# A change to a kernel

A Trainium2 kernel in raw Bass. Each change is traced through the code before it is run; then its result is given, and at the end why.

## The inputs

From the reference program:

~~~python
D_MODEL = 1024
BATCH = 1
SEQ = 256
DEPTH = 2
GRID_W = 64
CTX_LEN = 256
HEAD_DIM = 64
A_HEADS = 8
A_KV_HEADS = 2
A_GROUP = A_HEADS // A_KV_HEADS
B_HEADS = 4
C_GROUPS = 4
C_GROUP_DIM = 64
C_WIDTH = C_GROUPS * C_GROUP_DIM
POOL_WINDOWS = (2, 4, 8, 16)
NA_WIN_ROWS = 8
NA_WIN_COLS = 16
Q_BLOCK = 128
ROPE_THETA = 10000.0
AXIS_ROPE_DIM = HEAD_DIM // 2
N_BRANCHES = 3
D_FF = 2816
N_EXPERTS = 8
TOP_K = 2
D_FF_EXPERT = 3584
N_DENSE_LAYERS = (DEPTH + 1) // 2
N_MOE_LAYERS = DEPTH // 2
EPS = 1e-6
A_Q = A_HEADS * HEAD_DIM
A_KV = A_KV_HEADS * HEAD_DIM
B_W = B_HEADS * HEAD_DIM
IN_SPLITS = (A_Q, A_KV, A_KV, B_W, B_W, B_W, C_WIDTH, N_BRANCHES * D_MODEL)
IN_COLS = sum(IN_SPLITS)
kernel_name = "hybrid_parallel_gqa_natten_pool_moe_diffusion"
_drawn_inputs = setup_inputs
def setup_inputs(seed: int = 0) -> dict:
    key = jax.random.key(seed)
    ks = jax.random.split(key, 32)
    f32 = jnp.float32
    D = D_MODEL
    def nrm(k, shape, scale):
        return jax.random.normal(k, shape, f32) * scale
    return {
        "x": nrm(ks[0], (BATCH, SEQ, D), 1.0),
        "c": nrm(ks[1], (BATCH, D), 1.0),
        "ctx": nrm(ks[2], (BATCH, CTX_LEN, D), 1.0),
        "c_ctx": nrm(ks[3], (D,), 1.0),
        "w_mod": nrm(ks[4], (DEPTH, D, 6 * D), 0.5 * D ** -0.5),
        "b_mod": nrm(ks[5], (DEPTH, 6 * D), 0.02),
        "norm1_g": 1.0 + nrm(ks[6], (DEPTH, D), 0.02),
        "norm2_g": 1.0 + nrm(ks[7], (DEPTH, D), 0.02),
        "w_in": nrm(ks[8], (DEPTH, D, IN_COLS), D ** -0.5),
        "q_norm_g": 1.0 + nrm(ks[9], (DEPTH, HEAD_DIM), 0.02),
        "k_norm_g": 1.0 + nrm(ks[10], (DEPTH, HEAD_DIM), 0.02),
        "na_rel_bias": nrm(ks[11], (DEPTH, B_HEADS, 2 * NA_WIN_ROWS - 1, 2 * NA_WIN_COLS - 1), 0.5),
        "pool_w": nrm(ks[12], (DEPTH, C_GROUPS, C_GROUP_DIM, C_GROUP_DIM), C_GROUP_DIM ** -0.5),
        "pool_scale": 1.0 + nrm(ks[13], (DEPTH, C_WIDTH), 0.1),
        "w_branch_a": nrm(ks[14], (DEPTH, A_Q, D), A_Q ** -0.5),
        "w_branch_b": nrm(ks[15], (DEPTH, B_W, D), B_W ** -0.5),
        "w_branch_c": nrm(ks[16], (DEPTH, C_WIDTH, D), C_WIDTH ** -0.5),
        "w_out": nrm(ks[17], (DEPTH, D, D), D ** -0.5),
        "ffn_w1": nrm(ks[18], (N_DENSE_LAYERS, D, D_FF), D ** -0.5),
        "ffn_w3": nrm(ks[19], (N_DENSE_LAYERS, D, D_FF), D ** -0.5),
        "ffn_w2": nrm(ks[20], (N_DENSE_LAYERS, D_FF, D), D_FF ** -0.5),
        "router_w": nrm(ks[21], (N_MOE_LAYERS, D, N_EXPERTS), D ** -0.5),
        "router_b": nrm(ks[22], (N_MOE_LAYERS, N_EXPERTS), 0.01),
        "moe_w1": nrm(ks[23], (N_MOE_LAYERS, N_EXPERTS, D, D_FF_EXPERT), D ** -0.5),
        "moe_w3": nrm(ks[24], (N_MOE_LAYERS, N_EXPERTS, D, D_FF_EXPERT), D ** -0.5),
        "moe_w2": nrm(ks[25], (N_MOE_LAYERS, N_EXPERTS, D_FF_EXPERT, D), D_FF_EXPERT ** -0.5),
        "final_g": 1.0 + nrm(ks[26], (D,), 0.02),
    }
def setup_inputs(seed=0):
    import zlib
    import numpy as np
    out = dict(_drawn_inputs(seed))
    spreads = {}
    factors = {'norm1_g': 7.039,
     'norm2_g': 3.814,
     'q_norm_g': 8.0,
     'k_norm_g': 8.0,
     'na_rel_bias': 5.724,
     'router_b': 4.63,
     'final_g': 2.79}
    for name, (base, spread) in spreads.items():
        noise = np.random.default_rng([zlib.crc32(name.encode()), seed]).standard_normal(out[name].shape)
        drawn = base * np.exp(spread * noise) if base else spread * noise
        out[name] = __import__('jax').numpy.asarray(drawn.astype(out[name].dtype))
    for name, factor in factors.items():
        out[name] = (out[name] * factor).astype(out[name].dtype)
    return out
~~~

## The kernel

This version passes the check below. Parts that the changes do not touch are left out, as marked.

~~~python
from contextlib import ExitStack
import numpy as np
import concourse.bass as bass
from concourse import mybir
F32 = mybir.dt.float32
F32R = mybir.dt.float32r
I32 = mybir.dt.int32
ALU = mybir.AluOpType
ACT = mybir.ActivationFunctionType
AX = mybir.AxisListType.X
P = 128
D = 1024
DC = D // P
S = 256
T = 2 * S
CTX, LAT = 0, 1
DEPTH = 2
HD = 64
GRID_W = 64
# ... lines 20 to 26 left out
SLOTS = 96
PASSES = -(-S // SLOTS)
EPS = 1e-6
SLAB = 2048
RING = 3
# ... lines 32 to 41 left out
VEC_COLS = {}
_at = 0
for _name, _n in (("bmod", 48), ("g1", DC), ("g2", DC), ("gq", 1), ("gk", 1), ("pscale", 2)):
    for _l in range(DEPTH):
        VEC_COLS[_name, _l] = (_at, _at + _n)
        _at += _n
for _name, _n in (("final", DC), ("cond", 2 * DC), ("rw", DC * N_EXPERTS), ("rb", N_EXPERTS)):
    VEC_COLS[_name] = (_at, _at + _n)
# ... lines 50 to 55 left out
def attention_pairs(layer):
    streams = (LAT, CTX) if layer == 0 else (LAT,)
    return [(b, j, s) for b, n in (("A", 4), ("B", 2)) for j in range(n) for s in streams]
def attention_steps(layer):
    return [(p, t) for p, (_, _, stream) in enumerate(attention_pairs(layer))
            for t in range(2 if stream == LAT else 1)]
# ... lines 62 to 73 stand in the diff
    slabs, fills = [], []
    def mod(i):
        if i not in MOD_AT_START and i not in OUT_OF_RING:
            slabs.extend([("mod", 2 * i), ("mod", 2 * i + 1)])
        if i % 2 == 0:
            fills.append(("mod", i // 2))
    def turned_mod(g):
        fills.append(("turned_mod", g))
# ... lines 82 to 92 left out
    for layer in range(DEPTH):
# ... lines 94 to 101 left out
        fills.append(("kb", layer))
# ... lines 103 to 105 left out
        fills.extend(("in", layer, ("u", m)) for m in range(layer, 2))
        steps = len(attention_steps(layer))
        def scores(n):
            if n < steps:
# ... lines 110 to 121 stand in the diff
        for j in range(4):
            slabs.extend(("in", layer, W_IN_GATE + 4 * b + j) for b in range(3))
            fills.extend(("gate", layer, j, b, m) for b in range(3) for m in range(2))
            slabs.append(("proj", layer, j))
            fills.extend(("proj", layer, j, b, m) for b in range(3) for m in range(2))
        for j in range(4):
            slabs.append(("out", layer, j))
# ... lines 129 to 143 left out
SLABS, FILLS = schedule()
# ... lines 145 to 149 left out
    if key in OWN_PLACE or IN_TURN.index(key) < 2:
# ... lines 151 to 154 left out
SHARED.sort(key=SPLITS.get)
def last_fill(slab):
    kind = slab[0]
    if kind == "in":
        _, layer, s = slab
# ... lines 160 to 191 left out
HALF_PHASES = PHASES // 2
PAIRS = N_EXPERTS // 2
def build(nc, a):
    with ExitStack() as ctx:
        base = -(-nc.sbuf_base // 32) * 32
        def at(name, kb, shape, dt=F32):
            return nc.alloc_sbuf_tensor_at(name, shape, dt, offset=base + -(-int(kb * 1024) // 32) * 32)
        def sem(name):
            return ctx.enter_context(nc.semaphore(name))
# ... lines 201 to 232 left out
        QK_SQ = at("QK_SQ", 164, [P, 5, T])
        SQ_SUM = at("SQ_SUM", 176, [P, T])
        SQ = at("SQ", 180, [P, T])
        TMP = at("TMP", 184, [P, 2, T])
# ... lines 237 to 242 stand in the diff
        small = {}
        for name, n in (("cond", 34 * DC), ("modrow", 512), ("mod0", 96), ("mod1", 96), ("scale1", 2 * DC), ("scale2", 2 * DC),
                        ("rms", 4), ("rrms", 4), ("qks", 40), ("qkr", 40), ("gq8", 1),
                        ("sqrt", 1), ("mx", 48), ("nm", 48), ("rs", 48), ("ri", 48), ("t1", S)):
            kb = -(-kb * 1024 // 32) * 32 / 1024
            small[name] = at(f"s_{name}", kb, [P, n])
            kb += n * 4 / 1024
        assert kb <= 207, kb
        late_kb = [56, 64, 88, 96, 104] + [8 * ((len(SLABS) + i) % RING) for i in range(RING)] + [24, 32, 40, 48, 72, 80]
# ... lines 252 to 258 left out
        GE = at("GE", 166, [P, 2, 3, P])
# ... lines 260 to 287 left out
        MOD = [small["mod0"], small["mod1"]]
        def mod_vec(layer, part, chunk, stream):
            col = (part * DC + chunk) * 2 + (1 - stream)
# ... lines 291 to 296 left out
        pool_in = [sem(f"pool_in{l}") for l in range(DEPTH)]
# ... lines 298 to 300 left out
        bcast_ready = {k: sem(f"bcast_ready{i}") for i, k in enumerate(((0, 1), (0, 2), (1, 1), (1, 2)))}
        hi_ready, lo_pool, lo_dve = sem("hi_ready"), sem("lo_pool"), sem("lo_dve")
        h_hi_ready, h_lo_ready = ({k: sem(f"{n}{k[0]}{k[1]}") for k in ((0, 1), (0, 2), (1, 1))}
                                  for n in ("h_hi_ready", "h_lo_ready"))
        hid_hi_ready, hid_lo_ready = sem("hid_hi_ready"), sem("hid_lo_ready")
# ... lines 306 to 311 stand in the diff
        norms = [(0, 1), (0, 2), (1, 1), (1, 2)]
        sq_ready = {k: sem(f"sq_ready{i}") for i, k in enumerate(norms)}
        sq_summed = {k: sem(f"sq_summed{i}") for i, k in enumerate(norms)}
        stat_ready, final_rms, final_rrms = sem("stat_ready"), sem("final_rms"), sem("final_rrms")
        rrms_ready = {k: sem(f"rrms_ready{i}") for i, k in enumerate(norms)}
        tmp_ready = {k: sem(f"tmp_ready{i}") for i, k in enumerate(norms)}
        h_ready = {k: sem(f"h_ready{i}") for i, k in enumerate(norms)}
# ... lines 319 to 352 left out
        def wait_full(eng, key):
            n = FILLS[key]
            eng.wait_ge(full[n % BANKS], n // BANKS + 1)
        def wait_taken(eng, key):
            n = FILLS[key]
            eng.wait_ge(free[n % BANKS], n // BANKS + 1)
        def wait_mod(eng, i):
            if i % 2:
                wait_full(eng, ("mod", i // 2))
# ... lines 362 to 384 left out
        def root_col(layer, j, g, stream):
            tiles, first = (4, 2 * stream) if layer == 0 else (2, 0)
# ... lines 387 to 398 left out
        down = [bank[2], bank[3]]
# ... lines 400 to 423 left out
        def _(sp):
            def slab_source(key):
# ... lines 426 to 434 left out
                _, part, i = key
# ... lines 436 to 438 left out
            def load_slab(n, key):
                if n >= RING:
                    before = order[n - RING]
                    if is_split(before):
                        wait_parts(sp, before)
                    else:
                        wait_mod(sp, before[1] // 2)
                dst = ring[n % RING].rearrange("p k n -> p (k n)")[:, 0:slab_size(key)]
                sp.dma_start(dst, slab_source(key)).then_inc(slab_in[n % RING], 16)
            order = list(SLABS)
            def start_mod(i):
                for n in (2 * i, 2 * i + 1):
# ... lines 451 to 464 stand in the diff
            sp.dma_start(CONST[:], a["consts"]).then_inc(consts_in, 16)
            start_mod(1)
            start_mod(2)
            load_slab(0, order[0])
            start_mod(3)
            for n in range(1, len(order)):
# ... lines 471 to 485 stand in the diff
                if kind == "up":
                    src, row, n = a["moe_up"], (4 * g + i) * P, GROUPS * 4 * P
                else:
                    src, row, n = a["moe_w2"], (2 * g + i) * P, GROUPS * 2 * P
                sp.dma_start(moe_slab[k % MOE_RING][:].rearrange("p k n -> p (k n)"),
# ... lines 491 to 494 left out
            def expert_rest(e, i):
                for k in range(MOE_RING, N_EXPERT_SLABS):
                    wait_slab_used(sp, k - MOE_RING, i)
# ... lines 498 to 503 left out
            wait_taken(sp, ("proj", 1, 3, 2, 1))
            for k in range(5):
                stream_load(k)
            for k in range(RING):
                wait_parts(sp, ("out", 1, 4 - RING + k))
                stream_load(5 + k)
            wait_full(sp, ("out", 1, 3, 1))
            for k in range(5 + RING, MOE_RING):
                stream_load(k)
            for k in range(MOE_RING, len(STREAM)):
                sp.wait_ge(slab_used, k - MOE_RING + 1)
# ... lines 515 to 518 left out
            def final(again):
                for c in (0, 6, 2, 4):
                    if c in LAST_CHUNKS:
                        sp.wait_ge(out_pool, 2 * again + 2)
                    else:
                        sp.wait_ge(out_ready, 6 * again + c + 2)
                    sp.dma_start(a["out"][:, S * c:S * (c + 2)], OUT[:, c:c + 2, :].rearrange("p k n -> p (k n)"))\
                        .then_inc(out_done, 16)
                if again:
                    sp.wait_ge(out_done, 16 * DC)
            most = most_tokens(sp)
            final(0)
            overflow_steps(sp, most, overflow, lambda: [sp.sem_inc(s, 16 * ROUNDS) for s in moe_in], final)
            sp.wait_ge(out_done, 16 * DC // 2)
        @block.gpsimd
        def _(pool):
# ... lines 535 to 538 left out
            def h_low_parts(key):
                for c in range(DC):
                    pool.wait_ge(h_hi_ready[key], c + 1)
                    nc.gpsimd.tensor_tensor(H_LO[:, c, :], H_NEW[:, c % 4, :], H_HI[:, c, :].bitcast(F32),
                                            ALU.subtract).then_inc(h_lo_ready[key], 1)
# ... lines 544 to 587 left out
        def _(pe):
# ... lines 589 to 621 left out
            def mod(i):
                key, second = ("mod", i // 2), i % 2
                out = acc(key) if second else fill(key)
                if i in MOD_AT_START:
                    w = start_slab[2 * i:2 * i + 2]
                    pe.wait_ge(start_in[i], 32)
                elif i in OUT_OF_RING:
                    n = OUT_OF_RING.index(i)
                    w = side_slab[2 * (n % 2):2 * (n % 2) + 2]
                    pe.wait_ge(side_in[n % 2], 32 * (n // 2 + 1))
                else:
                    w = [slab(("mod", 2 * i + n))[0] for n in range(2)]
                for k in range(DC):
                    at = 34 * k + 2 - 2 * second
                    for n in range(2):
                        q = 2 * n + k % 2
                        ins = mm(out[32 * q:32 * q + 32, 0:256], small["cond"][:, at:at + 32], w[n][:, k, :],
                                 start=k < 2 and not second, stop=k >= DC - 2 and second == 1)
                if second:
                    filled(ins, key)
                else:
                    ins.then_inc(first_pair_made, 1)
            def turned_mod(g):
# ... lines 645 to 729 left out
            def qk_stat(layer):
                tq = 4 if layer == 0 else 2
                out = fill(("qkstat", layer))
                for j in range(5):
                    pe.wait_ge(qk_sq[layer], j + 1)
                    for t in range(tq if j < 4 else 4):
                        col = 2 * (j * tq + t)
# ... lines 737 to 739 left out
            def k_bcast(layer):
# ... lines 741 to 743 left out
                for t in range(4):
                    col = 2 * (4 * tq + t)
# ... lines 746 to 750 left out
            def rope(layer, chunks):
                for j in chunks:
# ... lines 753 to 755 left out
                    else:
                        wait_taken(pe, ("kb", layer))
# ... lines 758 to 764 left out
            def attention(layer):
                pairs, steps = attention_pairs(layer), attention_steps(layer)
                c_lat = lat_col(layer)
                def scores(n):
# ... lines 769 to 772 left out
                    q, keys, _ = place(branch, j)
# ... lines 774 to 807 left out
                def values(p, n):
                    branch, j, stream = pairs[p]
                    cols = place(branch, j)[2]
                    pe.wait_ge(turned_out[layer], 2 * n + 2)
                    if p == 0:
                        for name in (("av", 0), ("av", 1), ("bv", 0), ("bv", 1)):
                            wait_taken(pe, ("in", layer, name))
                    else:
                        pe.wait_ge(y_ready[layer], p)
                    tiles = 4 if stream == LAT else 2
                    for t in range(tiles):
                        for g in range(2):
                            ins = mm(pv_bank[HD * g:HD * g + HD, 0:S], V[:, t, cols[g]:cols[g] + HD],
                                     PT[:, (2 * p + g) % 4, t, :], start=t == 0, stop=t == tiles - 1)
# ... lines 822 to 834 stand in the diff
                        values(last_step(layer, n - 1), n - 1)
                values(len(pairs) - 1, len(steps) - 1)
            def pooling(layer):
# ... lines 838 to 902 left out
            def feed_forward():
                done = 0
                for part, n in enumerate(PART_CHUNKS):
                    for s in range(n // 2):
                        for name in ("w1", "w3"):
                            w = slab((name, part, s))
                            keys = [(name, part, s, m) for m in range(2)]
# ... lines 910 to 983 left out
            def gather_phase(j, out, experts=2):
                n = experts * SLOTS
                for c in range(2):
                    col = P * (2 * j + c)
# ... lines 988 to 1024 left out
            def down_slab(n, i, w, made):
                g = n % GROUPS
                pe.wait_ge(ge_ready, made)
                for kk in range(2):
                    k = 2 * i + kk
                    rows = [GE[:, n % 2, t, 32 * k:32 * k + 32] for t in range(3)]
# ... lines 1031 to 1034 left out
            def scatter_quarter(n, out):
                for c in range(2):
                    col = P * (2 * n + c)
# ... lines 1038 to 1040 left out
            def stream():
# ... lines 1042 to 1051 left out
                for n in range(STEPS):
                    e, g = divmod(n, GROUPS)
                    rows = HALF_PHASES * (e // 2) if g == 0 and e % 2 == 0 else None
# ... lines 1055 to 1082 left out
            def expert(e, i, again):
# ... lines 1084 to 1093 left out
                for g in range(GROUPS):
                    rows = HALF_PHASES * (i - PAIRS) if g == 0 else None
# ... lines 1096 to 1159 left out
        def _(act):
            af = nc.scalar.activation
# ... lines 1162 to 1184 left out
            def norm(key, lo, hi):
# ... lines 1186 to 1195 left out
                scale = small["scale1" if w == 1 else "scale2"]
# ... lines 1197 to 1203 left out
                for c in range(DC):
# ... lines 1205 to 1208 left out
                    for n, stream in enumerate((CTX, LAT) if lo == 0 else (LAT,)):
                        col = 2 * c + (1 - stream)
                        af(dst[:, S * stream:S * stream + S], TMP[:, c % 2, S * n:S * n + S], ACT.Identity,
                           scale=scale[:, col:col + 1], bias=mod_vec(layer, part, c, stream))\
# ... lines 1213 to 1219 left out
            def in_proj(layer):
# ... lines 1221 to 1235 left out
                for m in range(2):
                    key = ("in", layer, ("bq", m))
                    wait_full(act, key)
                    af(BQ[:, m, 0:nq], acc(key)[:, 0:nq], ACT.Copy, scale=HD ** -0.5).then_inc(freed(key), 1)
# ... lines 1240 to 1244 left out
                for m in range(2):
                    key = ("in", layer, ("bk", m))
                    wait_full(act, key)
                    af(BK[:, m, :], acc(key)[:], ACT.Copy).then_inc(freed(key), 1)
# ... lines 1249 to 1259 left out
            def attention(layer):
                pairs, steps = attention_pairs(layer), attention_steps(layer)
                def exps(n):
# ... lines 1263 to 1267 left out
                    for g in range(2):
                        key = ("score", layer, n, g)
                        for qt in (t,) if stream == LAT else range(2):
                            lo, hi = (0, T) if stream == LAT else (S * qt, S * qt + S)
                            col = 4 * p + 2 * qt + g
                            root = root_col(layer, j, g, stream) + 2 * qt
                            scale = small["qkr"][:, root:root + 1] if branch == "A" else 1.0
# ... lines 1275 to 1277 left out
                def turned_copy(n):
                    p, t = steps[n]
                    for g in range(2):
# ... lines 1281 to 1289 left out
                        af(dst, src, ACT.Copy).then_inc(turned_out[layer], 1)
                def result(p):
                    branch, j, stream = pairs[p]
                    chunk = j if branch == "A" else 4 + j
                    col = lat_col(layer) if stream == LAT else 0
                    act.wait_ge(pv_full[layer], p + 1)
                    af(Y[:, chunk, col:col + S], pv_bank[:, 0:S], ACT.Copy).then_inc(y_ready[layer], 1)
# ... lines 1297 to 1299 left out
                for n in range(len(steps)):
                    if n + 1 < len(steps):
                        exps(n + 1)
                    if ended(n - 2) is not None:
                        result(ended(n - 2))
# ... lines 1305 to 1312 stand in the diff
                result(len(pairs) - 1)
            def pooling(layer):
                nq = S * len(streams_of(layer))
                for p in range(2):
                    key = ("pool", layer, p)
                    wait_full(act, key)
                    af(DT[:, p, 0:nq], acc(key)[:, 0:nq], ACT.Copy).then_inc(freed(key), 1)
# ... lines 1320 to 1325 left out
            def merge(layer):
# ... lines 1327 to 1330 left out
                for k in range(0, DC, 2):
                    af(Y_HI[:, k:k + 2, 0:nq], Y[:, k:k + 2, 0:nq], ACT.Copy).then_inc(y_hi_ready[layer], 1)
                def m_rounded(j):
                    for m in range(2):
                        wait_taken(act, ("proj", layer, j, 2, m))
                        af(M_HI[:, 2 * j + m, 0:nq], M[:, m, 0:nq], ACT.Copy).then_inc(m_hi_ready[layer], 1)
                for j in range(4):
                    for b in range(3):
                        for m in range(2):
# ... lines 1340 to 1344 left out
                            af(GATE[:, i, 0:nq], acc(key)[:, 0:nq], ACT.Sigmoid).then_inc(freed(key), 1)
# ... lines 1346 to 1352 left out
            def feed_forward():
                before = None
                q = 0
                for part, n in enumerate(PART_CHUNKS):
                    for s in range(n // 2):
                        for m in range(2):
                            key = ("w1", part, s, m)
                            wait_full(act, key)
# ... lines 1361 to 1366 stand in the diff
                            wait_taken(act, before + (m,))
                            af(HID_HI[:, 2 * s + m, :], HID[:, q % 4, :], ACT.Copy).then_inc(hid_hi_ready, 1)
                            q += 1
# ... lines 1370 to 1372 left out
            def gathered_out(made, j, places, src):
                act.wait_ge(gathered, made)
                rows = src[:, 0:2 * len(places) * SLOTS].rearrange("p (c e n) -> p c e n", c=2, e=len(places))
# ... lines 1376 to 1378 left out
            def silu(n):
                af(SE[:, n % 2, 0:256].rearrange("p (b n) -> p b n", b=2),
                   up[0][:].rearrange("p (b w n) -> p b w n", b=2, w=2)[:, :, 0, :], ACT.Silu)
                af(SE[:, n % 2, 256:384], up[1][:, 0:P], ACT.Silu).then_inc(se_ready, 1)
            def token_high_parts(e):
                weight = SLOT_W[:, e % 2:e % 2 + 1]
                act.wait_ge(slot_w_ready, e + 1)
                af(YTOK_HI[:, 0:512], down[0][0:SLOTS, :], ACT.Copy, scale=weight).then_inc(ytok_hi, 1)
                act.wait_ge(ylast_ready, 3 * e + 1)
                af(YTOK_HI[:, 512:768], down[1][0:SLOTS, 0:256], ACT.Copy, scale=weight).then_inc(ytok_hi, 1)
                act.wait_ge(ylast_ready, 3 * e + 3)
                af(YTOK_HI[:, 768:1024], YLAST[:], ACT.Copy, scale=weight).then_inc(ytok_hi, 1)
            def stream():
                for n in range(STEPS):
# ... lines 1393 to 1398 left out
                    if e and g == 0:
                        act.wait_ge(slab_used, STREAM_AT["down", n - 1, 1] + 1)
                        token_high_parts(e - 1)
                act.wait_ge(slab_used, STREAM_AT["down", STEPS - 1, 1] + 1)
# ... lines 1403 to 1413 left out
            af(small["cond"][:].rearrange("p (k n) -> p k n", n=34)[:, :, 2:4],
               vec("cond").rearrange("p (k n) -> p k n", n=2), ACT.Silu).then_inc(cond_ready, 1)
            squares((0, 1), 0, T, range(DC), lambda c: act.wait_ge(x_in, 16))
            act.wait_ge(consts_in, 16)
            for layer in L:
# ... lines 1419 to 1437 left out
                if layer == 0:
                    feed_forward()
                    def down_added(c):
                        wait_taken(act, ("down", 2, c // 2, c % 2))
# ... lines 1442 to 1445 left out
            for i in range(4):
# ... lines 1447 to 1454 left out
                af(HTOK_HI[:, t, 512 * half:512 * half + 512], src[:], ACT.Copy).then_inc(htok_act, 1)
            act.wait_ge(routed, 1)
            af(EX[:], R1[:], ACT.Exp).then_inc(ex_ready, 1)
# ... lines 1458 to 1463 left out
            def final(again):
                for c in range(DC):
                    act.wait_ge(x_added, 4 * N_EXPERTS * PASSES if again else 4 * (N_EXPERTS - 1) + c // 2 + 1)
                    af(SQF[:, c, :], XT[:, c, S:T], ACT.Square).then_inc(sqf_ready, 1)
# ... lines 1468 to 1471 left out
                af(RMSF[:], up[0][:, 0:S], ACT.Sqrt, scale=1.0 / D, bias=eps).then_inc(final_rms, 1)
# ... lines 1473 to 1477 left out
        def _(dve):
# ... lines 1479 to 1484 left out
            def mod(i):
                if i % 2 == 0:
                    return
                key, row = ("mod", i // 2), 256 * (i // 2 % 2)
                wait_full(dve, key)
                v.tensor_copy(small["modrow"][:, row:row + 256], acc(key)[:, 0:256]).then_inc(freed(key), 1)
            def turned_mod(g):
                key = ("turned_mod", g)
                wait_full(dve, key)
                layer, part = divmod(g, 6)
                lo = VEC_COLS["bmod", layer][0] + 8 * part
                for q in range(2):
                    src = acc(key)[:, 0:16].rearrange("p (m a s r) -> p a s m r", m=2, a=2, s=2)[:, q]
                    b = VEC[:, lo + 4 * q:lo + 4 * q + 4].rearrange("p (s m) -> p s m", s=2).unsqueeze(3)\
                        .to_broadcast([P, 2, 2, 2])
                    c = 16 * part + 8 * q
                    ins = v.tensor_tensor(MOD[layer][:, c:c + 8].rearrange("p (s m r) -> p s m r", s=2, m=2),
# ... lines 1502 to 1514 stand in the diff
                n = FILLS["stat", key]
                dve.wait_ge(free[n % BANKS], n // BANKS + 1)
                v.reciprocal(small["rrms"][:, 0:tiles], small["rms"][:, 0:tiles]).then_inc(rrms_ready[key], 1)
                if key == (0, 1):
                    mod(2)
                dve.wait_ge(bcast_ready[key], 1)
                streams = 2 if lo == 0 else 1
                for c in range(DC):
# ... lines 1523 to 1528 left out
                    if c >= 2:
                        dve.wait_ge(h_ready[key], streams * (c - 1))
                    v.tensor_tensor(TMP[:, c % 2, 0:hi - lo], XT[:, c, lo:hi], turned[0][:, 0:hi - lo],
                                    ALU.mult).then_inc(tmp_ready[key], 1)
# ... lines 1533 to 1539 left out
            def residuals(layer, part, keys, norm_key):
                for c, key in enumerate(keys):
                    residual(layer, part, key, c)
                    if norm_key and c >= 2:
                        sum_squares(norm_key, *x_range(layer), c - 1)
                    if norm_key == (1, 2) and c in (1, 3):
                        low_half(("out", 1, 2 + c // 2))
# ... lines 1547 to 1572 left out
            def qk_norm(layer):
# ... lines 1574 to 1578 left out
                for j in range(4):
                    dve.wait_ge(qk_sq[layer], j + 1)
                    q = QK[:, j, 0:hi - lo]
                    v.tensor_scalar(q, q, small["gq8"][:, 0:1], None, ALU.mult).then_inc(q_gained[layer], 1)
                wait_taken(dve, ("qkstat", layer))
                v.reciprocal(small["qkr"][:, 0:cols], small["qks"][:, 0:cols]).then_inc(qk_rrms[layer], 1)
# ... lines 1585 to 1588 left out
                v.scalar_tensor_tensor(QK[:, 4, :], QK[:, 4, :], VEC[:, k_lo:k_lo + 1], acc(key)[:], ALU.mult,
                                       ALU.mult).then_inc(freed(key), 1)
# ... lines 1591 to 1595 left out
                wait_taken(dve, ("kb", layer))
                rope(layer, 4)
            def rope(layer, j):
# ... lines 1599 to 1602 left out
                v.tensor_tensor(small["t1"][:], acc(key)[:, 0:S], const("sin"), ALU.mult).then_inc(freed(key), 1)
# ... lines 1604 to 1606 left out
                v.tensor_tensor(x, x, small["t1"][:], ALU.add).then_inc(qk_ready[layer], 1)
                dve.wait_ge(qk_ready[layer], j + 1)
            def attention(layer):
# ... lines 1610 to 1613 left out
                def maxima(n):
# ... lines 1615 to 1633 left out
                    else:
                        v.tensor_scalar(nm, mx, -1.0, None, ALU.mult).then_inc(nm_ready[layer], 1)
                def normalise(n):
# ... lines 1637 to 1641 left out
                    for g in range(2):
# ... lines 1643 to 1645 left out
                        else:
                            for qt in range(2):
                                x = PR[:, n % 2, g, S * qt:S * qt + S]
                                c = lo + 2 * qt + g
                                ins = v.tensor_scalar(x, x, small["ri"][:, c:c + 1], None, ALU.mult)
                        ins.then_inc(p_ready[layer], 1)
                maxima(0)
                maxima(1)
                for n in range(len(steps)):
                    normalise(n)
                    if n + 2 < len(steps):
# ... lines 1657 to 1663 stand in the diff
                slabs = []
                for j in range(4):
                    slabs += [("in", 1, W_IN_GATE + 4 * b + j) for b in range(3)] + [("proj", 1, j)]
                slabs += [("out", 1, j) for j in range(2)]
                if layer == 1:
                    low_half(slabs[0])
                    low_half(slabs[1])
# ... lines 1671 to 1674 left out
                for j in range(4):
# ... lines 1676 to 1678 left out
                    for b in range(3):
                        for m in range(2):
# ... lines 1681 to 1685 left out
                            if b == 0:
                                if j:
                                    dve.wait_ge(m_lo_ready[layer], 2 * (j - 1) + m + 1)
                                v.tensor_tensor(dst, g, acc(key)[:, 0:nq], ALU.mult).then_inc(freed(key), 1)
                            else:
                                link(v.tensor_tensor(TMP[:, m, 0:nq], g, acc(key)[:, 0:nq], ALU.mult))
                                wait_taken(dve, ("proj", layer, j, b - 1, m))
                                v.tensor_tensor(dst, dst, TMP[:, m, 0:nq], ALU.add).then_inc(freed(key), 1)
# ... lines 1694 to 1701 left out
                    if layer == 1:
                        low_half(slabs[4 * j + 5])
                    if j < 3:
                        m_low()
            def residual(layer, part, key, c):
                streams = streams_of(layer)
                wait_full(dve, key)
                for n, stream in enumerate(streams):
                    x = XT[:, c, S * stream:S * stream + S]
# ... lines 1711 to 1718 stand in the diff
                            k1, k3 = ("w1", part, s, m), ("w3", part, s, m)
                            wait_taken(dve, k1)
                            wait_full(dve, k3)
                            if q >= 4:
                                dve.wait_ge(hid_lo_ready, q - 3)
# ... lines 1724 to 1730 stand in the diff
                for t in range(2):
                    key = ("logit", t)
                    wait_full(dve, key)
                    ins = v.tensor_tensor(lg[:, t, :], acc(key)[:, 0:N_EXPERTS], rb, ALU.add)
# ... lines 1735 to 1737 left out
                mine = lg[:].unsqueeze(3).to_broadcast([P, 2, 8, 8])
# ... lines 1739 to 1796 left out
            def gathered_out(made, j, places, src):
                dve.wait_ge(gathered, made)
                rows = src[:, 0:2 * len(places) * SLOTS].rearrange("p (c e n) -> p c e n", c=2, e=len(places))
# ... lines 1800 to 1802 left out
            def gated(n, made):
                dve.wait_ge(se_ready, made)
# ... lines 1805 to 1909 left out
            def final(again):
# ... lines 1911 to 1914 left out
                for c in range(LAST_CHUNKS[0]):
                    v.scalar_tensor_tensor(OUT[:, c, :], XT[:, c, S:T], VEC[:, lo + c:lo + c + 1], RINVF[:],
                                           ALU.mult, ALU.mult).then_inc(out_ready, 1)
            final(0)
            overflow_steps(dve, most, expert, skip, final)
def constants():
    c = np.zeros((P, N_CONST), np.float32)
    def put(name, value):
        lo, hi = CONST_COLS[name]
# ... lines 1924 to 1940 left out
    col = p % GRID_W
# ... lines 1942 to 1956 left out
    pool = pool.reshape(2, P, 4 * S).transpose(1, 0, 2).reshape(P, -1)
    return c, np.ascontiguousarray(pool)
def slabs(w):
    k, n = w.shape
    w = w.reshape(k // P, P, n // 256, 256).transpose(2, 1, 0, 3)
# ... lines 1962 to 1968 stand in the diff
           moe_w1, moe_w3, moe_w2, final_g):
    a = {}
# ... lines 1971 to 1977 stand in the diff
    a["w_out"] = np.concatenate([slabs(w) for w in w_out])
    a["ffn_w1"], a["ffn_w3"] = slabs(ffn_w1[0]), slabs(ffn_w3[0])
    f0 = 0
    for part, n in enumerate(PART_CHUNKS):
        a[f"ffn_w2_{part}"] = slabs(ffn_w2[0, P * f0:P * (f0 + n)])
        f0 += n
    w = np.stack([moe_w1[0], moe_w3[0]]).reshape(2, N_EXPERTS, 4, 2, P, GROUPS, 4, P)
    a["moe_up"] = np.ascontiguousarray(w.transpose(1, 5, 2, 4, 3, 6, 0, 7)).reshape(-1, SLAB)
# ... lines 1986 to 1991 left out
        lo, hi = VEC_COLS[name]
# ... lines 1993 to 2030 left out
~~~

## The check

Each version is built for the chip and then run in the instruction-level simulator with its race detector on. The run must end, and the outputs must be finite and agree with the reference within bounds. A version can fail by a data race, a semaphore race, a deadlock, NaN or inf, wrong values, a read of memory that it has not written, or a refusal by the build. The simulator fills memory that was never written with NaN and refuses most reads of bytes that still belong to an earlier tile.

## Change 1, to the kernel above

~~~diff
--- before.py
+++ after.py
@@ -62,12 +62,22 @@
 def last_step(layer, s):
     steps = attention_steps(layer)
     return steps[s][0] if s + 1 == len(steps) or steps[s + 1][0] != steps[s][0] else None
-MOD_FIRST = (4, 16)
+MOD_FIRST = 4
 def mod_beside(layer, s):
-    return None if s % 3 == 2 else MOD_FIRST[layer] + 2 * (s // 3) + s % 3
+    q, i = divmod(s, 3)
+    return MOD_FIRST + q + i if layer == 0 and q % 2 == 0 and i < 2 else None
 def turned_beside(layer, s):
-    return MOD_FIRST[layer] // 2 + s // 3 if s % 3 == 2 else None
-OUT_OF_RING = [mod_beside(_l, _s) for _l in range(DEPTH) for _s in range(len(attention_steps(_l))) if _s % 3 == 1]
+    q, i = divmod(s, 3)
+    return (MOD_FIRST + q) // 2 if layer == 0 and q % 2 == 0 and i == 2 else None
+OUT_OF_RING = [mod_beside(0, _s) for _s in range(len(attention_steps(0))) if _s % 3 == 1 and mod_beside(0, _s)]
+MOD_GROUPS = 5
+ROW_SLABS = [(part, i) for part in range(MOD_GROUPS, 12) for i in range(4)]
+ROW_STREAMS = [2 if part <= 7 else 1 for part, _ in ROW_SLABS]
+def row_sums(r):
+    return 2 * sum(ROW_STREAMS[:r])
+ROW_LOADS = {4: 2, 7: 1, 9: 1, 11: 1, 13: 1, 14: 1, 15: 1, 16: 1, 17: 1, 19: 1, 21: 1, 23: 1, 25: 2, 26: 2, 27: 2,
+             28: 2, 29: 1, 30: 3, 32: 3}
+assert sum(ROW_LOADS.values()) == len(ROW_SLABS)
 def is_split(slab):
     return slab[0] != "mod"
 def schedule():
@@ -110,12 +120,13 @@
                 fills.extend(("score", layer, n, g) for g in range(2))
         scores(0)
         scores(1)
-        mod(mod_beside(layer, 0))
+        if layer == 0:
+            mod(mod_beside(layer, 0))
         for n in range(steps):
             scores(n + 2)
             if n and mod_beside(layer, n) is not None:
                 mod(mod_beside(layer, n))
-            elif n:
+            if turned_beside(layer, n) is not None:
                 turned_mod(turned_beside(layer, n))
         fills.extend(("pool", layer, p) for p in range(2))
         fills.extend(("poolw", layer, p) for p in range(2))
@@ -237,6 +248,9 @@
         DT = at("DT", 164, [P, 2, T])
         H_NEW = at("H_NEW", 168, [P, 4, T])
         PW = at("PW", 188, [P, 2, P])
+        COND_ROW = at("COND_ROW", 164, [P, 2, D])
+        row_slab = [at(f"row_slab{i}", kb, [P, 2, D]) for i, kb in enumerate((172, 180))]
+        ROW_OUT = at("ROW_OUT", 148, [P, 2, D])
         CONST = at("CONST", 189, [P, N_CONST])
         VEC = at("VEC", 195, [P, N_VEC])
         kb = 195 + N_VEC * 4 / 1024
@@ -306,6 +320,9 @@
         full = [sem(f"full{i}") for i in range(BANKS)]
         free = [sem(f"free{i}") for i in range(BANKS)]
         cond_ready, cond_zeroed = sem("cond_ready"), sem("cond_zeroed")
+        cond_row_in, cond_row_ready = sem("cond_row_in"), sem("cond_row_ready")
+        row_in = [sem(f"row_in{i}") for i in range(2)]
+        rows_made, row_parts_made = sem("rows_made"), sem("row_parts_made")
         first_pair_made = sem("first_pair_made")
         dve_seq = sem("dve_seq")
         L = range(DEPTH)
@@ -451,14 +468,25 @@
                     sp.dma_start(start_slab[n][:].rearrange("p k n -> p (k n)"), a["w_mod"][n]).then_inc(start_in[i], 16)
             def side_load(i):
                 n = OUT_OF_RING.index(i)
-                layer = int(i >= MOD_FIRST[1])
-                if i < MOD_FIRST[layer] + 4:
-                    wait_full(sp, ("in", layer, ("u", 1)))
+                if n < 2:
+                    wait_full(sp, ("in", 0, ("u", 1)))
                 else:
                     wait_mod(sp, OUT_OF_RING[n - 2])
                 for m in range(2):
                     sp.dma_start(side_slab[2 * (n % 2) + m][:].rearrange("p k n -> p (k n)"), a["w_mod"][2 * i + m])\
                         .then_inc(side_in[n % 2], 16)
+            ffn_at = SLABS["w1", 0, 0]
+            row_at = iter(range(len(ROW_SLABS)))
+            def row_loads(n):
+                if n == 4:
+                    sp.wait_ge(h_lo_ready[0, 2], DC)
+                    sp.dma_start(COND_ROW[:].rearrange("p a n -> p (a n)"), a["cond_row"]).then_inc(cond_row_in, 16)
+                for _ in range(ROW_LOADS.get(n, 0)):
+                    r = next(row_at)
+                    if r >= 2:
+                        sp.wait_ge(rows_made, row_sums(r - 1))
+                    sp.dma_start(row_slab[r % 2][:].rearrange("p a n -> p (a n)"), a["w_mod_rows"][r])\
+                        .then_inc(row_in[r % 2], 16)
             sp.dma_start(VEC[:], a["vecs"]).then_inc(vecs_in, 16)
             start_mod(0)
             sp.dma_start(XT[:].rearrange("p k n -> p (k n)"), a["xt"]).then_inc(x_in, 16)
@@ -471,15 +499,18 @@
                 if order[n] == ("w3", 0, 1):
                     wait_full(sp, ("out", 0, 3, 1))
                     sp.dma_start(POOL[:].rearrange("p a g n -> p (a g n)"), a["pool_mat"]).then_inc(pool_in[1], 16)
+                if order[n] == ("in", 1, 2):
+                    sp.wait_ge(rows_made, row_sums(len(ROW_SLABS)))
                     sp.dma_start(BIAS[:].rearrange("p a h n -> p (a h n)"), a["rel_bias"][1]).then_inc(bias_in[1], 16)
                 load_slab(n, order[n])
+                if n >= ffn_at:
+                    row_loads(n - ffn_at)
                 if order[n][0] == "mod" and order[n][1] % 2 == 0:
                     i = order[n][1] // 2
-                    first = MOD_FIRST[i >= MOD_FIRST[1]]
-                    if i == first + 2:
+                    if i == MOD_FIRST + 2:
                         side_load(i - 1)
                         side_load(i + 1)
-                    elif i > first + 2 and i + 1 in OUT_OF_RING:
+                    elif i > MOD_FIRST + 2 and i + 1 in OUT_OF_RING:
                         side_load(i + 1)
             def expert_load(k, e):
                 kind, g, i = EXPERT_SLABS[k]
@@ -822,13 +853,14 @@
                     ins.then_inc(pv_full[layer], 1)
                 scores(0)
                 scores(1)
-                mod(mod_beside(layer, 0))
+                if layer == 0:
+                    mod(mod_beside(layer, 0))
                 for n in range(len(steps)):
                     if n + 2 < len(steps):
                         scores(n + 2)
                     if n and mod_beside(layer, n) is not None:
                         mod(mod_beside(layer, n))
-                    elif n:
+                    if turned_beside(layer, n) is not None:
                         turned_mod(turned_beside(layer, n))
                     turn(n)
                     if n and last_step(layer, n - 1) is not None:
@@ -1305,8 +1337,8 @@
                     turned_copy(n)
                 if ended(len(steps) - 2) is not None:
                     result(ended(len(steps) - 2))
-                for i in OUT_OF_RING:
-                    if (i >= MOD_FIRST[1]) == layer:
+                if layer == 0:
+                    for i in OUT_OF_RING:
                         wait_mod(act, i)
                 for _ in range(2):
                     high_part()
@@ -1361,6 +1393,9 @@
                             if before:
                                 wait_taken(act, before + (m,))
                             af(SILU[:, m, :], acc(key)[:], ACT.Silu).then_inc(freed(key), 1)
+                        if before is None:
+                            act.wait_ge(cond_row_in, 16)
+                            af(COND_ROW[:], COND_ROW[:], ACT.Silu).then_inc(cond_row_ready, 1)
                         before = ("w3", part, s)
                         high_part()
                         for m in range(2):
@@ -1502,13 +1537,17 @@
                                           src, b, ALU.add)
                 ins.then_inc(freed(key), 1)
             def scale(layer, w):
-                wait_taken(dve, ("turned_mod", 6 * layer + (1 if w == 1 else 4)))
                 part = 1 if w == 1 else 4
+                if 6 * layer + part < MOD_GROUPS:
+                    wait_taken(dve, ("turned_mod", 6 * layer + part))
+                else:
+                    dve.wait_ge(row_parts_made, 2 if w == 1 else 3)
+                streams = 1 if (layer, w) == (1, 2) else 2
                 lo = VEC_COLS[f"g{w}", layer][0]
-                g = VEC[:, lo:lo + DC].unsqueeze(2).to_broadcast([P, DC, 2])
+                g = VEC[:, lo:lo + DC].unsqueeze(2).to_broadcast([P, DC, streams])
                 v.scalar_tensor_tensor(
-                    small[f"scale{w}"][:].rearrange("p (a b) -> p a b", b=2),
-                    MOD[layer][:, 16 * part:16 * part + 16].rearrange("p (a b) -> p a b", b=2),
+                    small[f"scale{w}"][:].rearrange("p (a b) -> p a b", b=2)[:, :, 0:streams],
+                    MOD[layer][:, 16 * part:16 * part + 16].rearrange("p (a b) -> p a b", b=2)[:, :, 0:streams],
                     1.0, g, ALU.add, ALU.mult).then_inc(scale_ready, 1)
             def norm(key, lo, hi):
                 tiles = (hi - lo) // P
@@ -1657,7 +1696,7 @@
                         maxima(n + 2)
                     if mod_beside(layer, n) is not None:
                         mod(mod_beside(layer, n))
-                    else:
+                    if turned_beside(layer, n) is not None:
                         turned_mod(turned_beside(layer, n))
             def merge(layer):
                 nq = S * len(streams_of(layer))
@@ -1711,8 +1750,38 @@
                     ins = v.scalar_tensor_tensor(x, acc(key)[:, S * n:S * n + S], mod_vec(layer, part, c, stream), x,
                                                  ALU.mult, ALU.add)
                 ins.then_inc(freed(key), 1)
+            row_of = iter([(r, m) for r in range(len(ROW_SLABS)) for m in range(2)])
+            def mod_rows(n):
+                for _ in range(n):
+                    r, m = next(row_of, (None, None))
+                    if r is None:
+                        return
+                    group, i = ROW_SLABS[r]
+                    layer, part = divmod(group, 6)
+                    streams = ROW_STREAMS[r]
+                    if m == 0:
+                        dve.wait_ge(row_in[r % 2], 16 * (r // 2 + 1))
+                    w = row_slab[r % 2][:, m, :]
+                    for n in range(streams):
+                        col = (part * DC + 2 * i + m) * 2 + n
+                        k = row_sums(r) + m * streams + n
+                        if k >= 2:
+                            dve.wait_ge(rows_made, k - 1)
+                        v.scalar_tensor_tensor(ROW_OUT[:, k % 2, :], w, 1.0, COND_ROW[:, n, :], ALU.mult, ALU.mult,
+                                               accum_out=MOD[layer][:, col:col + 1]).then_inc(rows_made, 1)
+                    if m == 0:
+                        continue
+                    if (group, i) in ((5, 3), (7, 3), (11, 3)):
+                        dve.wait_ge(rows_made, row_sums(r + 1))
+                        first = {5: 5, 7: 0, 11: 2}[group]
+                        chunks = DC * (part + 1 - first)
+                        made = MOD[layer][:, 16 * first:16 * (part + 1)].rearrange("p (c s) -> p c s", s=2)[:, :, 0:streams]
+                        lo = VEC_COLS["bmod", layer][0] + DC * first
+                        b = VEC[:, lo:lo + chunks].unsqueeze(2).to_broadcast([P, chunks, streams])
+                        v.tensor_tensor(made, made, b, ALU.add).then_inc(row_parts_made, 1)
             def feed_forward():
                 q = 0
+                dve.wait_ge(cond_row_ready, 1)
                 for part, n in enumerate(PART_CHUNKS):
                     for s in range(n // 2):
                         for m in range(2):
@@ -1724,7 +1793,17 @@
                             v.tensor_tensor(HID[:, q % 4, :], SILU[:, m, :], acc(k3)[:], ALU.mult)\
                                 .then_inc(freed(k3), 1)
                             q += 1
-                    residuals(0, 5, [("down", part, c // 2, c % 2) for c in range(DC)], (1, 1) if part == 2 else None)
+                            if m == 1 or part == 2:
+                                mod_rows(2 if m == 1 and part < 2 else 2 + 2 * m)
+                    if part == 0:
+                        dve.wait_ge(row_parts_made, 1)
+                    keys = [("down", part, c // 2, c % 2) for c in range(DC)]
+                    if part == 2:
+                        residuals(0, 5, keys, (1, 1))
+                        continue
+                    for c, key in enumerate(keys):
+                        residual(0, 5, key, c)
+                        mod_rows(1 + part)
             def route():
                 rb = vec("rb")
                 lg = R1
@@ -1962,7 +2041,7 @@
     return np.ascontiguousarray(w).reshape(n // 256, P, k // P * 256)
 def by_chunk(x):
     return x.reshape(-1, P).T
-_ORDER = ["w_mod", "w_in", "w_proj", "w_out", "ffn_w1", "ffn_w3", "ffn_w2_0", "ffn_w2_1", "ffn_w2_2", "moe_up",
+_ORDER = ["w_mod", "w_mod_rows", "cond_row", "w_in", "w_proj", "w_out", "ffn_w1", "ffn_w3", "ffn_w2_0", "ffn_w2_1", "ffn_w2_2", "moe_up",
           "moe_w2", "xt", "vecs", "consts", "pool_mat", "pool_w", "rel_bias"]
 def layout(x, c, ctx, c_ctx, w_mod, b_mod, norm1_g, norm2_g, w_in, q_norm_g, k_norm_g, na_rel_bias, pool_w,
            pool_scale, w_branch_a, w_branch_b, w_branch_c, w_out, ffn_w1, ffn_w3, ffn_w2, router_w, router_b,
@@ -1971,7 +2050,11 @@
     heads = np.array([h for j in range(4) for h in (j, 4 + j)])
     cols = (heads[:, None] * HD + np.arange(HD)).reshape(-1)
     w_in = np.concatenate([w_in[:, :, cols], w_in[:, :, 512:]], axis=2)
-    a["w_mod"] = np.concatenate([slabs(w) for w in w_mod])
+    a["w_mod"] = np.concatenate([slabs(w) for w in w_mod])[:4 * MOD_GROUPS]
+    rows = np.concatenate([w.T for w in w_mod]).reshape(-1, 2, P, D).transpose(0, 2, 1, 3)
+    a["w_mod_rows"] = np.ascontiguousarray(rows[4 * MOD_GROUPS:]).reshape(-1, P, SLAB)
+    a["cond_row"] = np.ascontiguousarray(np.broadcast_to(
+        np.concatenate([c[0], c_ctx]).reshape(1, 2 * D), (P, 2 * D)))
     a["w_in"] = np.concatenate([slabs(w) for w in w_in])
     proj = np.concatenate([w_branch_a[:, cols], w_branch_b, w_branch_c], axis=1)
     a["w_proj"] = np.concatenate([slabs(w) for w in proj])
~~~

### Trace

1. The diff in order.
- `MOD_FIRST = 4`, `mod_beside`, `turned_beside`, `OUT_OF_RING`: fewer matmul-made modulation groups. New `ROW_SLABS`, `ROW_STREAMS`, `row_sums`, `ROW_LOADS`.
- `schedule`: fewer mod slabs and fills, so ring slots and banks shift.
- Buffers: `COND_ROW` at 164 (8 KiB), `row_slab` at 172 and 180, `ROW_OUT` at 148.
- Six semaphores.
- SP: `side_load`, `row_loads`, later `BIAS` load. PE: conditional mod and turn.
- ACT: mod waits in layer 0 only, Silu on `COND_ROW`.
- DVE: `scale`, attention, `mod_rows`, `feed_forward`.
- Host: truncated `w_mod`, new `w_mod_rows` and `cond_row`.

2. Which groups remain? Layer 0 has 12 pairs and 18 steps, so q is 0 to 5. q=0 gives mods 4, 5 and turn 2; q=2 gives 6, 7 and 3; q=4 gives 8, 9 and 4. Groups 0 to 4 come from matmuls, and `MOD_GROUPS = 5`. Layer 1 gives None everywhere. The schedule and PE have the same branches in the same order. At n=0 turned is None and DVE `mod(4)` returns as even. The fill orders agree.

3. Side slabs: `OUT_OF_RING` is [5, 7, 9]. When slab ("mod", 12) is loaded, i=6 issues side 5 and 7, both on `n < 2`. With i=8, `i + 1` = 9 is issued after `wait_mod(sp, 5)`, which needs only side 5. PE waits 32·(2//2+1) = 64 on `side_in[0]`, matching two loads of 32. Highest index used is 19, and `[:4 * MOD_GROUPS]` keeps 20 slabs. No starvation here.

4. Row layout: each `w.T` is [6144, 1024]; reshape(-1, 2, 128, 1024) gives 24 slabs per layer, 4 per group. `rows[20:]` starts at group 5, part 5 of layer 0. That leaves 28 slabs, equal to 7·4. Each slab is [P, 2048] against `[P, 2, D]`. Chunk `2 * i + m` matches. `col` with n=0 is LAT, as `mod_vec` adds `1 - stream`, and `cond_row` has `c[0]` first. Values line up.

5. Bias adds: (5,3) covers columns 80:96 with 2 streams; (7,3) covers 0:32; (11,3) covers 32:96, stream 0 only. Bias chunks begin at `DC * first`. Each waits `row_sums(r + 1)`, so accumulators have landed. Layer 1's CTX columns in parts 2 to 5 stay unwritten; `scale` takes `streams = 1` at (1, 2), and layer 1 residuals go by `streams_of`, LAT alone by the merge widths. No NaN source is visible.

6. `ROW_OUT[:, k % 2]`: is there an unordered write after write? k=2 waits `rows_made` ≥ 1, so k=0 is done; the last, k=79, waits 78, so k=77 is done. Only DVE increments the counter, reaching 2·(12·2+16) = 80. The inner `for n` shadows the argument after `range(n)` was evaluated, harmlessly. The Trainium skill describes an accumulator output for Vector ops; both tensors are fp32 SBUF at partition 0, hence one start quadrant, and 1.0 is an immediate. Legal.

7. Row slab reuse: r waits `row_sums(r - 1)`, meaning slabs 0 to r-2 were consumed. For r=2 that is 4, all of slab 0. For r=27 it is slabs 0 to 25. DVE waits 16·(r//2+1); only one load per semaphore is in flight. That closes both directions.

8. Can SP and DVE block each other? `PART_CHUNKS` is not printed; 22 chunks in the likely split 8, 8, 6 give FFN slabs 0–11, 12–23, 24–33. Consumption: part 0 gives 8 items beside w slabs and 8 beside residuals, part 1 gives 8 and 16, part 2 gives 6 per s. Total 58 against 56, the surplus returning on None.
- First: n=4 loads r=0, 1 without row waits. n=7, r=2 waits slab 0, consumed after FFN slabs 0, 1.
- n=9, r=3 brings (5,3), whose bias add precedes `dve.wait_ge(row_parts_made, 1)`.
- Middle: n=14, r=6 waits slab 4, consumed at part 0 c=0, 1, needing FFN slab 8. n=25, r=14 waits slab 12, at part 1 c=0, needing slab 20.
- Last: n=30, r=24 waits slab 22, at part 2 s=0 m=1. n=32, r=25 waits slab 23, at s=1 m=0, needing slabs 26, 27.
SP always waits on something already loaded.

9. The reverse: DVE at s=1 m=1 needs row 25, hence FFN slab 32, hence slab 29 split. By then DVE has freed w3 of s=1 before `mod_rows`, so ACT and PE can go on to s=2. The exact `high_part` distance is partly left out, but `for _ in range(2): high_part()` shows two ahead, which covers slab 29.

10. The new ACT wait: `act.wait_ge(cond_row_in, 16)` stands before `high_part()` in the first trip. The load comes after slab 4, which waits for slab 1's parts. Is slab 1's high half behind this wait? With two high parts ahead, slabs 0 and 1 are already done. DVE's `cond_row_ready` wait does not feed `w1`'s Silu. `h_lo_ready[0, 2]` comes from Pool. Not a cycle on what is shown.

11. Memory at 164 to 188: `DT`, `H_NEW`, `QK_SQ`, `SQ_SUM`, `SQ`, `TMP` overlap it. The SP wait on `h_lo_ready[0, 2]` ≥ 8 follows Pool's last read of `H_NEW`, which follows ACT's reads of `TMP` and the squares. Afterwards part 2 residuals call `sum_squares`, but all 56 items are issued before them on DVE, a strict FIFO; ACT's squares wait for freed `down` keys of later DVE instructions. Ordered.

12. `ROW_OUT` at 148 sits where the unprinted map decides. The delayed `BIAS` load now waits `row_sums(len(ROW_SLABS))` = 80, consistent with an overlap with `BIAS`. That wait comes before slab ("in", 1, 2), after n=32, so all row loads have been issued. Placement of `HID` and `SILU` is left out.

13. `scale(1, 1)` waits `row_parts_made` ≥ 2, `scale(1, 2)` waits 3. The call sites are left out. Placed after the FFN on DVE they pass; a call before it would hang, and nothing printed puts it there. The gate of `residual(1, 2, …)` is read long after the third add, with PE fills released by later DVE instructions in between.

14. Parts 0 and 1 now call `residual` directly; with norm key None, `residuals` did nothing more. Same arithmetic.

15. Weighing: no printed line gives a fault. The residual doubt lies in unseen call sites, the map around 148, and the split lookahead. The riskiest new access is the row DMA into 172 to 188 over norm scratch, closed by `sp.wait_ge(h_lo_ready[0, 2], DC)` and by the items running out before part 2's residuals. The forecast is a pass.

Verdict before the run: it passes the check (chance of passing: 77 in 100).

### Result

The version passed the check. It also gave the right result on a Trainium2 chip.

## Why change 1 passed

A near version failed with a data race:

~~~text
RaceCondition: Single-core race (core 0)
WRITE(ROW_OUT_108) without proper synchronization with prior op WRITE(ROW_OUT_108) which is DVE instruction #280, but this WRITE is only synchronized with DVE instructions through #277.
[cut]
~~~

From that version to this one (the hunks that bear on the fault; one other is left out):

~~~diff
--- before.py
+++ after.py
@@ -73,4 +73,7 @@
 MOD_GROUPS = 5
 ROW_SLABS = [(part, i) for part in range(MOD_GROUPS, 12) for i in range(4)]
+ROW_STREAMS = [2 if part <= 7 else 1 for part, _ in ROW_SLABS]
+def row_sums(r):
+    return 2 * sum(ROW_STREAMS[:r])
 ROW_LOADS = {4: 2, 7: 1, 9: 1, 11: 1, 13: 1, 14: 1, 15: 1, 16: 1, 17: 1, 19: 1, 21: 1, 23: 1, 25: 2, 26: 2, 27: 2,
              28: 2, 29: 1, 30: 3, 32: 3}
@@ -248,5 +251,5 @@
         COND_ROW = at("COND_ROW", 164, [P, 2, D])
         row_slab = [at(f"row_slab{i}", kb, [P, 2, D]) for i, kb in enumerate((172, 180))]
-        ROW_OUT = at("ROW_OUT", 148, [P, D])
+        ROW_OUT = at("ROW_OUT", 148, [P, 2, D])
         CONST = at("CONST", 189, [P, N_CONST])
         VEC = at("VEC", 195, [P, N_VEC])
@@ -482,5 +485,5 @@
                     r = next(row_at)
                     if r >= 2:
-                        sp.wait_ge(rows_made, r - 1)
+                        sp.wait_ge(rows_made, row_sums(r - 1))
                     sp.dma_start(row_slab[r % 2][:].rearrange("p a n -> p (a n)"), a["w_mod_rows"][r])\
                         .then_inc(row_in[r % 2], 16)
@@ -498,5 +501,5 @@
                     sp.dma_start(POOL[:].rearrange("p a g n -> p (a g n)"), a["pool_mat"]).then_inc(pool_in[1], 16)
                 if order[n] == ("in", 1, 2):
-                    sp.wait_ge(rows_made, len(ROW_SLABS))
+                    sp.wait_ge(rows_made, row_sums(len(ROW_SLABS)))
                     sp.dma_start(BIAS[:].rearrange("p a h n -> p (a h n)"), a["rel_bias"][1]).then_inc(bias_in[1], 16)
                 load_slab(n, order[n])
@@ -1762,11 +1765,13 @@
                     for n in range(streams):
                         col = (part * DC + 2 * i + m) * 2 + n
-                        ins = v.scalar_tensor_tensor(ROW_OUT[:], w, 1.0, COND_ROW[:, n, :], ALU.mult, ALU.mult,
-                                                     accum_out=MOD[layer][:, col:col + 1])
+                        k = row_sums(r) + m * streams + n
+                        if k >= 2:
+                            dve.wait_ge(rows_made, k - 1)
+                        v.scalar_tensor_tensor(ROW_OUT[:, k % 2, :], w, 1.0, COND_ROW[:, n, :], ALU.mult, ALU.mult,
+                                               accum_out=MOD[layer][:, col:col + 1]).then_inc(rows_made, 1)
                     if m == 0:
                         continue
-                    ins.then_inc(rows_made, 1)
                     if (group, i) in ((5, 3), (7, 3), (11, 3)):
-                        dve.wait_ge(rows_made, r + 1)
+                        dve.wait_ge(rows_made, row_sums(r + 1))
                         first = {5: 5, 7: 0, 11: 2}[group]
                         chunks = DC * (part + 1 - first)
~~~

The easiest place to break is the junk output of the row sums. Each `scalar_tensor_tensor` writes a full row into `ROW_OUT`, though only `accum_out` is used. In the near version `ROW_OUT` was one row, `[P, D]`, and `rows_made` rose once per slab, so consecutive sums rewrote the same bytes with no wait. The message names that pair of DVE writes: #280 was still open, and the engine had synchronised only through #277.

Here `ROW_OUT` has two rows, every sum increments `rows_made`, and sum k first runs `dve.wait_ge(rows_made, k - 1)`. The count k - 1 means sums 0 to k-2 are complete, and sum k-2 was the last writer of row `k % 2`. For k=2 the wait is 1; for k=79 it is 78. The total is 2·(12·2 + 16·1) = 80.

The SP waits were rescaled with it: `row_sums(r - 1)` before a row slab is refilled, and `row_sums(len(ROW_SLABS))` = 80 before `BIAS` is loaded.

The deciding rule comes from the message: issue order on the Vector engine does not order two overlapping writes. The Trainium skill's Vector engine page denies such safety for a read after a write. No printed line reads `ROW_OUT`, so the near version would likely give right values on a chip; not run.

The trace in hindsight. The forecast was right. Step 6 decided it: it asked about the unordered write after write on `ROW_OUT[:, k % 2]` and closed it with the wait values 1 and 78, which recount correctly. Step 11 gives a false reason: it calls the row sums ordered before part 2's `sum_squares` because DVE is a strict FIFO, and by the rule above issue order alone is not enough. Its conclusion holds because the last `mod_rows` item waits for `row_sums(28)` = 80, so every sum has completed before any later DVE instruction starts. The 28 slabs, 80 sums, and room for 58 items against 56 also recount. Step 8 assumed the split 8, 8, 6 for `PART_CHUNKS`, step 10 inferred the slab lookahead, and steps 12 and 13 rested on an unprinted map and unprinted call sites. The pass settles those doubts for the simulator: no overlap race at 148, no hang in the slab lookahead, and no early `scale` call. The separate chip run gave the right result.

To carry over. When a loop of Vector instructions with an accumulator output is added, check that the unused main output is also ordered against its previous writer, and that every wait on the counter is rescaled when its increment moves from once per slab to once per instruction.
